# A change to a kernel

A Trainium2 kernel in Tile for eight cores. Each change is traced through the code before it is run; then its result is given, and at the end why.

## The inputs

From the reference program:

~~~python
D_MODEL = 1024
BATCH = 1
SEQ = 256
DEPTH = 1
DEC_BATCH = 1
DEC_SEQ = 1024
PAST_LEN = 256
GRID_W = 64
NA_HEADS = 8
NA_HEAD_DIM = D_MODEL // 16
NA_WIDTH = NA_HEADS * NA_HEAD_DIM
NA_KH = 8
NA_KW = 16
POOL_WINDOWS = (2, 4, 8, 16)
POOL_GROUPS = 4
POOL_WIDTH = D_MODEL // 4
POOL_GROUP_DIM = POOL_WIDTH // POOL_GROUPS
CONV_WIDTH = D_MODEL // 4
CONV_K = 31
N_BRANCH = 3
N_IN = 3 * NA_WIDTH + POOL_WIDTH + 2 * CONV_WIDTH + N_BRANCH * D_MODEL
FFN_HIDDEN = ((8 * D_MODEL + 3 * 256 - 1) // (3 * 256)) * 256
N_MOD = 6
EPS = 1e-6
NEG_INF = -1e30
kernel_name = "hybrid_na_pool_conv_prefix_dit_step"
_drawn_inputs = setup_float32
def setup_float32(seed: int = 0) -> dict:
    key = jax.random.key(0)
    ks = jax.random.split(key, 32)
    def nrm(k, shape, scale):
        return scale * jax.random.normal(k, shape, jnp.float32)
    D = D_MODEL
    kv_shape = (DEC_BATCH, DEPTH, PAST_LEN, NA_HEADS, NA_HEAD_DIM)
    return {
        "x_prompt": nrm(ks[0], (BATCH, SEQ, D), 1.0),
        "x_sample": nrm(ks[1], (DEC_BATCH, DEC_SEQ, D), 1.0),
        "cache_k": nrm(ks[2], kv_shape, 1.0),
        "cache_v": nrm(ks[3], kv_shape, 1.0),
        "c": nrm(ks[4], (DEC_BATCH, D), 1.0),
        "c_ctx": nrm(ks[5], (D,), 1.0),
        "w_mod": nrm(ks[6], (DEPTH, D, N_MOD * D), 0.5 * D ** -0.5),
        "b_mod": nrm(ks[7], (DEPTH, N_MOD * D), 0.02),
        "norm1_g": 1.0 + nrm(ks[8], (DEPTH, D), 0.05),
        "norm2_g": 1.0 + nrm(ks[9], (DEPTH, D), 0.05),
        "w_in": nrm(ks[10], (DEPTH, D, N_IN), D ** -0.5),
        "b_gate": nrm(ks[11], (DEPTH, N_BRANCH * D), 0.02),
        "rpb": nrm(ks[12], (DEPTH, NA_HEADS, 2 * NA_KH - 1, 2 * NA_KW - 1), 0.1),
        "w_oa": nrm(ks[13], (DEPTH, NA_WIDTH, D), NA_WIDTH ** -0.5),
        "w_pool": nrm(ks[14], (DEPTH, POOL_GROUPS, POOL_GROUP_DIM, POOL_GROUP_DIM), POOL_GROUP_DIM ** -0.5),
        "pool_scale": 1.0 + nrm(ks[15], (DEPTH, POOL_WIDTH), 0.05),
        "w_ob": nrm(ks[16], (DEPTH, POOL_WIDTH, D), POOL_WIDTH ** -0.5),
        "w_dw": nrm(ks[17], (DEPTH, CONV_K, CONV_WIDTH), CONV_K ** -0.5),
        "b_dw": nrm(ks[18], (DEPTH, CONV_WIDTH), 0.02),
        "conv_norm_g": 1.0 + nrm(ks[19], (DEPTH, CONV_WIDTH), 0.05),
        "conv_norm_b": nrm(ks[20], (DEPTH, CONV_WIDTH), 0.02),
        "w_oc": nrm(ks[21], (DEPTH, CONV_WIDTH, D), CONV_WIDTH ** -0.5),
        "w_out": nrm(ks[22], (DEPTH, D, D), D ** -0.5),
        "w_gu": nrm(ks[23], (DEPTH, D, 2 * FFN_HIDDEN), D ** -0.5),
        "w_down": nrm(ks[24], (DEPTH, FFN_HIDDEN, D), FFN_HIDDEN ** -0.5),
        "final_g": 1.0 + nrm(ks[25], (D,), 0.05),
    }
def setup_float32(seed=0):
    import zlib
    import numpy as np
    out = dict(_drawn_inputs(seed))
    spreads = {}
    factors = {'cache_k': 6.071,
     'cache_v': 5.044,
     'norm2_g': 3.706,
     'b_gate': 8.0,
     'rpb': 64.0,
     'pool_scale': 7.856,
     'b_dw': 8.0,
     'conv_norm_g': 8.0,
     'conv_norm_b': 33.991}
    for name, (base, spread) in spreads.items():
        noise = np.random.default_rng([zlib.crc32(name.encode()), seed]).standard_normal(out[name].shape)
        drawn = base * np.exp(spread * noise) if base else spread * noise
        out[name] = __import__('jax').numpy.asarray(drawn.astype(out[name].dtype))
    for name, factor in factors.items():
        out[name] = (out[name] * factor).astype(out[name].dtype)
    return out
def setup_inputs():
    return {k: jnp.asarray(v).astype(jnp.bfloat16) for k, v in setup_float32(0).items()}
~~~

## The kernel

This version passes the check below. Parts that the changes do not touch are left out, as marked.

~~~python
import numpy as np
from concourse import bass, mybir
from concourse.masks import make_identity
from concourse.replica_groups import (
    PhysicalAddress,
    get_dma_mask_from_physical,
    logical_to_physical_core_id,
)
from concourse.kernels.custom_comms.mesh import tile_mesh_allgather_device
BF = mybir.dt.bfloat16
F32 = mybir.dt.float32
ALU = mybir.AluOpType
AF = mybir.ActivationFunctionType
AX = mybir.AxisListType
GROUPS = [list(range(8))]
NEG = -1e30
NW = 21
def input_shard_spec():
    eight = ("core_a", "core_b", "hbm")
    return {
        "cache_k": (None, None, None, eight, None),
        "cache_v": (None, None, None, eight, None),
        "rpb": (None, eight, None, None),
    }
# ... lines 25 to 43 left out
def kernel(tc, ins, outs):
    nc = tc.nc
    V, S, G, T = nc.vector, nc.scalar, nc.gpsimd, nc.tensor
# ... lines 47 to 51 left out
    rpad_d = nc.dram_tensor("rpad_d", [15, 128], BF)
# ... lines 53 to 56 left out
    PE = mybir.EngineType.PE
    sync_dep = mybir.DependencyInfo(mybir.DependencyClass.Sync, mybir.DependencyReason.DATA)
    with tc.tile_pool(name="c", bufs=1) as cp, \
         tc.tile_pool(name="w", bufs=NW) as wpool, \
         tc.tile_pool(name="t", bufs=2) as tp, \
         tc.tile_pool(name="ps", bufs=1, space=bass.MemoryType.PSUM) as pp, \
         tc.manual_schedule(engines={PE, mybir.EngineType.Activation, mybir.EngineType.DVE, mybir.EngineType.SP}):
        def mm():
            return pp.tile([128, 512], F32, name="mm", tag="mm", bufs=3)
        def mmb():
            return pp.tile([128, 1024], BF, name="mmb", tag="mm", bufs=3)
        def mm2():
            return pp.tile([128, 1024], F32, name="sp", tag="sp", bufs=2)
        issued = []
        def wload(src, shape, after=None):
            t = wpool.tile(shape, BF, name="wt", tag="w")
            d = nc.sync.dma_start(out=t[:], in_=src)
            if len(issued) >= 3:
                tc.add_manual_dep(d.ins, issued[-3].ins.name, sync_dep, reason="queue depth")
            if after is not None:
                tc.add_manual_dep(d.ins, after.ins.name, sync_dep, reason="exchange first")
            issued.append(d)
            return t
        def win_tile(c0, after=None):
            return wload(w_in[:, c0:c0 + 256].rearrange("(k p) n -> p k n", p=128), [128, 8, 256], after)
        def all_to_all(out, src, name):
            with tc.collective(replica_groups=GROUPS, shared_outs=[out], sems=1, stream=name) as cc:
                inc = cc.remote_dma_broadcast_einops(out, src, remote_sem=cc.sems[0], rearrange="R P S F -> S P R F")
                cc.wait_inc(cc.sems[0], inc, acquire=[out])
                return cc.last_trigger
        cT = cp.tile([128, 2, 8], BF, name="cT")
        S.dma_start(out=cT[:, 0, :], in_=ins["c"][0].rearrange("(p j) -> p j", j=8))
        S.dma_start(out=cT[:, 1, :], in_=ins["c_ctx"][:].rearrange("(p j) -> p j", j=8))
        early = cp.tile([128, 8192], BF, name="early", tag="gat2")
# ... lines 91 to 96 left out
        xc32 = cp.tile([32, 1024], BF, name="xc32")
# ... lines 98 to 102 left out
        idb = cp.tile([128, 128], BF, name="idb")
        make_identity(nc, idb[:])
        mhalf = cp.tile([128, 1], F32, name="mhalf")
        V.memset(mhalf[:], -0.5)
        epsc = cp.tile([128, 1], F32, name="epsc")
        V.memset(epsc[:], 1e-6)
        warm = cp.tile([1, 1], F32, name="warm")
        S.activation(warm[:], epsc[0:1, :], AF.Tanh)
        o256 = cp.tile([128, 128], BF, name="o256")
        V.memset(o256[:], 1.0 / 256)
        o1024 = cp.tile([128, 128], BF, name="o1024")
        V.memset(o1024[:], 1.0 / 1024)
        onef = cp.tile([128, 128], F32, name="onef")
        V.memset(onef[:], 1.0)
        wbd = cp.tile([128, 2, 128], BF, name="wbd")
        V.memset(wbd[:], 0.0)
        rp = cp.tile([15, 128], BF, name="rp")
        V.memset(rp[:], 0.0)
        bb = cp.tile([128, 16, 64], BF, name="bb", tag="bb")
        V.memset(bb[:], 0.0)
        cth = cp.tile([128, 2, 8], F32, name="cth")
        S.activation(cth[:], cT[:], AF.Tanh, scale=0.5)
        vra = cp.tile([56, 128], BF, name="vra")
        S.dma_start(out=vra[0:8, :], in_=ins["norm1_g"][0].rearrange("(a p) -> a p", p=128))
        S.dma_start(out=vra[8:56, :], in_=ins["b_mod"][0].rearrange("(a p) -> a p", p=128))
        sT = cp.tile([128, 2, 8], BF, name="sT")
        V.scalar_tensor_tensor(sT[:], cth[:], 1.0, cT[:], op0=ALU.add, op1=ALU.mult)
        def heat(n):
            w_ = pp.tile([128, 8, 128], BF, name="heat", tag="pt")
            for i in range(n):
                T.transpose(w_[:, i % 8, :], idb[:], idb[:])
        recv = cp.tile([128, 8, 480], BF, name="recv", tag="recv")
        V.memset(recv[64:128, :, :], 0.0)
        heat(32)
        def norm1a(src, n, nm):
            ss = cp.tile([n, 1], F32, name="ss" + nm)
            S.activation(junk[0:n, :], src, AF.Square, accum_out=ss[:])
            return ss
        def norm1(src, dst, n, nm, ss=None):
            ss = norm1a(src, n, nm) if ss is None else ss
            V.tensor_scalar(ss[:], ss[:], 1.0 / 1024, 1e-6, op0=ALU.mult, op1=ALU.add)
            r = cp.tile([n, 1], F32, name="rs" + nm)
            pw_ = G.tensor_tensor(r[:], ss[:], mhalf[0:n, :], op=ALU.pow)
            V.tensor_scalar_mul(dst, src, r[:, 0:1])
            return pw_
        def modcols(wts, nb, name):
            ps = mm()
            for b in range(nb):
                for j in range(8):
                    T.matmul(ps[:, 2 * b:2 * b + 2], wts[b // 2][:, j, 128 * (b % 2):128 * (b % 2) + 128], sT[:, :, j],
                             start=(j == 0), stop=(j == 7))
            m = cp.tile([128, 2 * nb], F32, name=name)
            ev = V.tensor_scalar_mul(m[:], ps[:, 0:2 * nb], 0.5)
            al = cp.tile([128, 8, 2 * nb], F32, name=name + "a")
            tile_mesh_allgather_device(tc, al[:], m[:], "R p f -> S p R f", replica_groups=GROUPS, stream=name)
            return al[:].rearrange("p r (b q) -> p (r b) q", q=2), ev
        def two(v):
            return v.unsqueeze(2).to_broadcast((128, v.shape[1], 2))
# ... lines 161 to 164 left out
        vr = cp.tile([110, 128], BF, name="vr")
        row = 0
        vdmas = []
        for nm in ("norm2_g", "b_gate", "b_dw", "conv_norm_g", "conv_norm_b", "pool_scale"):
# ... lines 169 to 171 left out
        vdmas.append(G.dma_start(out=vr[40:102, :], in_=ins["w_dw"][0].rearrange("k (c p) -> (k c) p", p=128)))
        vdmas.append(G.dma_start(out=vr[102:110, :], in_=ins["final_g"][:].rearrange("(a p) -> a p", p=128)))
        for d in vdmas:
            tc.add_manual_dep(d.ins, pwc.ins.name, sync_dep, reason="later")
# ... lines 176 to 178 left out
        vta = cp.tile([128, 56], F32, name="vta")
        V.tensor_copy(vta[:], pva[:, 0:56])
        bmt = vta[:, 8:56]
        B1 = cp.tile([128, 8], F32, name="B1")
        V.scalar_tensor_tensor(B1[:], bmt[:, 8:16], 1.0, vta[:, 0:8], op0=ALU.add, op1=ALU.mult)
        wq.append(win_tile(256 * 1, ev1))
        hm = cp.tile([128, 2], F32, name="hm")
# ... lines 186 to 188 left out
        kcr = cp.tile([128, 2, 64], BF, name="kcr")
# ... lines 190 to 192 left out
        neg = cp.tile([128, 192], F32, name="neg")
        nc.sync.dma_start(out=neg[:], in_=neg_d[:, :])
        wq.append(win_tile(256 * 4))
        vc = cp.tile([128, 2, 64], BF, name="vc")
# ... lines 197 to 204 left out
        for k0 in (0, 4):
            ph = mmb()
            phs.append(ph)
            for k in range(k0, k0 + 4):
                T.transpose(ph[:, (k - k0) * 128:(k - k0) * 128 + 128], xn[:, 128 * k:128 * k + 128], idb[:])
        phc = mmb()
        for k in range(8):
            T.transpose(phc[:, 32 * k:32 * k + 32], xnc[:, 128 * k:128 * k + 128], idb[0:32, 0:32])
        heat(22)
        s1 = cp.tile([128, 8, 2], F32, name="s1")
        A1 = cp.tile([128, 8, 2], F32, name="A1")
        V.tensor_tensor(A1[:], a1[:, 8:16, :], two(vta[:, 0:8]), op=ALU.mult)
        V.tensor_tensor(A1[:], A1[:], two(B1[:]), op=ALU.add)
        V.tensor_tensor(s1[:], a1[:, 0:8, :], two(bmt[:, 0:8]), op=ALU.add)
        for k in range(4):
            a, b = (k, k + 4)
            o = 128 * k
            V.tensor_scalar(hT[:, a, 32:160], phs[0][:, o:o + 128], A1[:, a, 0:1], s1[:, a, 0:1], op0=ALU.mult, op1=ALU.add)
            S.activation(hT[:, b, 32:160], phs[1][:, o:o + 128], AF.Identity, scale=A1[:, b, 0:1], bias=s1[:, b, 0:1])
        hc = cp.tile([128, 8, 32], F32, name="hc", tag="th")
        V.tensor_tensor(hc[:], phc[:, 0:256].rearrange("p (k n) -> p k n", k=8), A1[:, :, 1:2].to_broadcast((128, 8, 32)), op=ALU.mult)
        V.tensor_tensor(hT[:, :, 160:192], hc[:], s1[:, :, 1:2].to_broadcast((128, 8, 32)), op=ALU.add)
        send = cp.tile([64, 8, 480], BF, name="send", tag="send")
        def qkv(t):
            ps = mm()
            pv2 = ps[:, 0:320].rearrange("p (b n) -> p b n", b=2)
            for b in range(2):
# ... lines 232 to 235 left out
            for h in range(2):
                dst = send[:, h0 + h:h0 + h + 3:2, o:o + 160]
                s_ = pv2[64 * h:64 * h + 64, :, :]
                ev = S.mul(dst, s_, 0.125) if t < 2 else S.copy(dst, s_)
            return ev
        norm1(xh, xnh, 64, "h", ssh)
# ... lines 242 to 247 left out
        for i, c in enumerate((0, 16, 192, 208)):
            q = 1 - i % 2
            dst = hT[:, :, c:c + 16]
            V.tensor_tensor(dst, phv[:, :, 16 * i:16 * i + 16], A1[:, :, q:q + 1].to_broadcast((128, 8, 16)), op=ALU.mult)
            V.tensor_tensor(dst, dst, s1[:, :, q:q + 1].to_broadcast((128, 8, 16)), op=ALU.add)
        V.tensor_scalar_mul(hT[:, :, 0:32], hT[:, :, 0:32], hm[:, 0:1])
        V.tensor_scalar_mul(hT[:, :, 192:224], hT[:, :, 192:224], hm[:, 1:2])
# ... lines 255 to 258 left out
        vt = cp.tile([128, 110], F32, name="vt")
        V.tensor_copy(vt[:], pv[:, 0:110])
        V.tensor_scalar_mul(vt[:, 8:32], vt[:, 8:32], 0.5)
        V.tensor_scalar_mul(vt[:, 34:38], vt[:, 34:38], 0.5)
        V.tensor_scalar_mul(vt[:, 40:102], vt[:, 40:102], 0.5)
        arena = cp.tile([128, 8192], BF, name="arena", tag="gat1")
        dg = arena[:, 0:3968].rearrange("p (k n) -> p k n", k=31)
        gt = arena[:, 4096:7936].rearrange("p (k n) -> p k n", k=24)
        for k0 in range(0, 31, 8):
            n = min(8, 31 - k0)
            G.tensor_tensor(dg[:, k0:k0 + n, :], idb[:].unsqueeze(1).to_broadcast((128, n, 128)),
                            vt[:, 41 + 2 * k0:40 + 2 * (k0 + n):2].unsqueeze(2).to_broadcast((128, n, 128)), op=ALU.mult)
        kcT = cp.tile([128, 256], BF, name="kcT")
        V.memset(kcT[64:128, :], 0.0)
# ... lines 273 to 278 left out
        all_to_all(recv[0:64, :, :], send[:], "qkv")
        gorder = [4, 5, 6, 7, 8, 9, 10, 11, 0, 1, 2, 3]
        wg = {gorder[0]: win_tile(2304 + 256 * gorder[0], sent)}
        wc[0] = win_tile(1536)
        wg[gorder[1]] = win_tile(2304 + 256 * gorder[1])
        for g in range(4):
            h = g % 2
            nc.sync.dma_start(out=wbd[64 * h:64 * h + 64, g // 2, 64 * h:64 * h + 64], in_=ins["w_pool"][0, g])
        rc = cp.tile([128, 2, 160], F32, name="rc")
        nc.sync.dma_start(out=rc[:], in_=rc_d[bass.ds(pid, 1), :, :, :].rearrange("o p c t -> (o p) c t"))
        wg.update({t: win_tile(2304 + 256 * t) for t in gorder[2:8]})
        wob = wload(ins["w_ob"][0].rearrange("(k p) n -> p k n", p=128), [128, 2, 1024])
        woc = wload(ins["w_oc"][0].rearrange("(k p) n -> p k n", p=128), [128, 2, 1024])
        for t in gorder[8:]:
            wg[t] = win_tile(2304 + 256 * t)
        wm2 = wload(wmod[:, bass.ds(pid * 512 + 2048, 256)].rearrange("(p j) n -> p j n", j=8), [128, 8, 256])
        wm3 = wload(wmod[:, bass.ds(pid * 512 + 2304, 256)].rearrange("(p j) n -> p j n", j=8), [128, 8, 256])
        woa = [wload(ins["w_oa"][0][256 * i:256 * i + 256, :].rearrange("(k p) n -> p k n", p=128), [128, 2, 1024]) for i in range(2)]
        wo = [wload(ins["w_out"][0][:, 256 * t:256 * t + 256].rearrange("(k p) n -> p k n", p=128), [128, 8, 256]) for t in range(4)]
        flip = cp.tile([128, 128], BF, name="flip")
        V.tensor_copy(flip[:], neg[:, 64:192])
        V.tensor_tensor(bb[:], bb[:], neg[:, 0:64].unsqueeze(1).to_broadcast((128, 16, 64)), op=ALU.add)
        bbi = cp.tile([128, 10, 64], BF, name="bbi")
        V.tensor_copy(bbi[:, 0:9, :], bb[:, 3:12, :])
# ... lines 303 to 305 left out
        def proj224(w):
            ps = mm()
            o = ps[:, 0:448].rearrange("p (b n) -> p b n", b=2)
            for b in range(2):
                for k in range(8):
                    T.matmul(o[:, b, :], w[:, k, 128 * b:128 * b + 128], hT[:, k, :], start=(k == 0), stop=(k == 7))
            return o
# ... lines 313 to 315 left out
        th = cp.tile([128, 2, 224], F32, name="th", tag="th")
        S.activation(th[:], cg, AF.Tanh, scale=0.5)
        hw = cp.tile([128, 2, 224], BF, name="hw")
        for (a, o, n) in segs:
            V.scalar_tensor_tensor(hw[:, :, o:o + n], th[:, :, a:a + n], 1.0, ca[:, :, a:a + n], op0=ALU.add, op1=ALU.mult)
        kvo = cp.tile([32, 1024], BF, name="kvo", tag="kvo")
        def new_kv():
            pkv = mmb()
            for kind in range(2):
                for h in range(8):
                    o = 512 * kind + 64 * h
                    c = 160 * (kind + 1) + 128
                    T.transpose(pkv[0:32, o:o + 64], send[:, h, c:c + 32], idb[0:64, 0:64])
            S.copy(kvo[:], pkv[0:32, :])
        xT = cp.tile([128, 8, 160], BF, name="xT", tag="xT")
        def residual():
            for k0 in (0, 4):
                ph = mmb()
                for k in range(k0, k0 + 4):
                    o = (k - k0) * 160
                    cs = slice(128 * k, 128 * k + 128)
                    T.transpose(ph[:, o:o + 128], xl[:, cs], idb[:])
                    T.transpose(ph[:, o + 128:o + 160], xc32[:, cs], idb[0:32, 0:32])
                S.copy(xT[:, k0:k0 + 4, :].rearrange("p k n -> p (k n)"), ph[:, 0:640])
        def gate(t):
            ps = mm()
            for b in range(2):
                for k in range(8):
                    T.matmul(ps[:, 160 * b:160 * b + 160], wg[t][:, k, 128 * b:128 * b + 128], hT[:, k, 32:192], start=(k == 0), stop=(k == 7))
            for b in range(2):
                i = 2 * t + b
                S.activation(gt[:, i, :], ps[:, 160 * b:160 * b + 160], AF.Tanh, scale=0.5, bias=vt[:, 8 + i:9 + i])
        def pool_mix():
            s2 = cp.tile([128, 2, 224], F32, name="s2")
            G.tensor_tensor(s2[:, :, 0:223], pw[:, :, 0:223], pw[:, :, 1:224], op=ALU.add)
            s4 = cp.tile([128, 2, 224], F32, name="s4")
            G.tensor_tensor(s4[:, :, 0:221], s2[:, :, 0:221], s2[:, :, 2:223], op=ALU.add)
            s8 = cp.tile([128, 224], F32, name="s8")
            G.tensor_tensor(s8[:, 0:217], s4[:, 1, 0:217], s4[:, 1, 4:221], op=ALU.add)
            s16 = cp.tile([128, 224], F32, name="s16")
            G.tensor_tensor(s16[:, 0:209], s8[:, 0:209], s8[:, 8:217], op=ALU.add)
            po_ = cp.tile([128, 2, 160], F32, name="po_")
            for (o, n, c) in ((16, 128, 0), (176, 32, 128)):
                for g, w in enumerate((2, 4, 8, 16)):
                    ph = slice(64 * (g % 2), 64 * (g % 2) + 64)
                    i = o - w // 2
                    s_ = (s2[ph, 0, i:i + n], s4[ph, 0, i:i + n], s8[ph, i:i + n], s16[ph, i:i + n])[g]
                    G.tensor_tensor(po_[ph, g // 2, c:c + n], s_, rc[ph, g // 2, c:c + n], op=ALU.mult)
            pl = cp.tile([128, 2, 160], BF, name="pl")
            for (o, n, c) in ((16, 128, 0), (176, 32, 128)):
                G.tensor_tensor(pl[:, :, c:c + n], po_[:, :, c:c + n], pw[:, :, o:o + n], op=ALU.subtract)
            return pl
        acc = cp.tile([128, 2, 192], F32, name="acc")
        acc2 = cp.tile([128, 192], F32, name="acc2")
        def conv0(ks):
            for k in ks:
                a = acc2[:] if k % 2 else acc[:, 0, :]
                w = vt[:, 40 + 2 * k:41 + 2 * k]
                if k == 0:
                    V.tensor_scalar(a, hw[:, 0, 1:193], w, vt[:, 32:33], op0=ALU.mult, op1=ALU.add)
                elif k == 1:
                    V.tensor_scalar(a, hw[:, 0, 2:194], w, None, op0=ALU.mult)
                else:
                    V.scalar_tensor_tensor(a, hw[:, 0, k + 1:k + 193], w, a, op0=ALU.mult, op1=ALU.add)
                if k == 30:
                    V.tensor_tensor(acc[:, 0, :], acc[:, 0, :], acc2[:], op=ALU.add)
        def conv1():
            ps = mm()
            for k in range(31):
                T.matmul(ps[:, 0:192], dg[:, k, :], hw[:, 1, k + 1:k + 193], start=(k == 0), stop=(k == 30))
            S.activation(acc[:, 1, :], ps[:, 0:192], AF.Identity, bias=vt[:, 33:34])
        vtok = cp.tile([128, 10, 64], BF, name="vtok")
        vcx = cp.tile([128, 3, 256], BF, name="vcx")
        for i in range(3):
            V.tensor_copy(vcx[:, i, :].rearrange("p (r n) -> p r n", r=8), recv[:, :, 160 * i + 128:160 * i + 160])
        pvv = mmb()
        for r in range(8):
            T.transpose(pvv[:, 64 * r:64 * r + 64], recv[0:64, r, 320:448], idb[0:64, 0:64])
# ... lines 394 to 396 left out
        osend = cp.tile([128, 8, 64], BF, name="osend")
        csend = cp.tile([32, 8, 64], BF, name="csend")
        def scores(r):
            sp = mm2()
            if r < 8:
                edge = r in (0, 1, 6, 7)
                j0 = (0, 0, 0, 1, 2, 3, 4, 4)[r]
                nl = 512 if edge else 640
                q = recv[:, r, 0:128]
                bias = bb[:, 2 * j0 - 2 * r + 7:2 * j0 - 2 * r + 15, :] if edge else bbi[:, 0:8, :]
                T.matmul(sp[:, nl:nl + 256], q, kcT[:], start=True, stop=True)
                T.matmul(sp[:, 0:512], q, recv[:, j0:j0 + 4, 160:288], start=True, stop=False)
                if not edge:
                    T.matmul(sp[:, 512:640], q, recv[:, j0 + 4, 160:288], start=True, stop=False)
                    T.matmul(sp[:, 512:640], flip[:], bbi[:, 8:10, :].rearrange("p a b -> p (a b)"), start=False, stop=True)
                T.matmul(sp[:, 0:512], flip[:], bias.rearrange("p a b -> p (a b)"), start=False, stop=True)
                n = nl + 256
                kb = [(128 * i, vtok[:, j0 + i, :]) for i in range(nl // 128)]
                kb += [(nl + 128 * i, vc[:, i, :]) for i in range(2)]
            else:
                a = r - 8
                n = 256
                T.matmul(sp[:, 0:256], vcx[:, 0, 128 * a:128 * a + 128], vcx[:, 1, :], start=True, stop=True)
                kb = [(128 * i, vtok[:, 8 + i, :]) for i in range(2)]
            mx = tp.tile([128, 1], F32, name="mx")
            V.tensor_reduce(mx[:], sp[:, 0:n], axis=AX.X, op=ALU.max, negate=True)
            p = tp.tile([128, 896], BF, name="p")
            sm = tp.tile([128, 1], F32, name="sm", bufs=3)
            S.activation(p[:, 0:n], sp[:, 0:n], AF.Exp, bias=mx[:], accum_out=sm[:])
            return r, p, sm, kb
        def turn(st):
            r, p, sm, kb = st
            pt = pp.tile([128, 8, 128], BF, name="pt", tag="pt")
            for i, (c, _) in enumerate(kb):
                T.transpose(pt[:, i, :], p[:, c:c + 128], idb[:])
            pts = tp.tile([128, 7, 128], BF, name="pts")
            nk = len(kb)
            S.copy(pts[:, 0:nk, :], pt[:, 0:nk, :])
            return r, pts, sm, kb
        def weigh(st):
            r, pts, sm, kb = st
            po = mm()
            for i, (c, v) in enumerate(kb):
                T.matmul(po[:, 0:64], pts[:, i, :], v, start=(i == 0), stop=(i == len(kb) - 1))
            ri = tp.tile([128, 1], F32, name="ri", bufs=3)
            V.reciprocal(ri[:], sm[:])
            if r < 8:
                return V.tensor_scalar_mul(osend[:, r, :], po[:, 0:64], ri[:])
            else:
                for i in range(4):
                    ps_ = slice(32 * i, 32 * i + 32)
                    V.tensor_scalar_mul(csend[:, 4 * (r - 8) + i, :], po[ps_, 0:64], ri[ps_, :])
        zb = cp.tile([128, 2, 160], BF, name="zb")
        def pool_out():
            ps = mm()
            for b in range(2):
                T.matmul(ps[:, 160 * b:160 * b + 160], wbd[:, b, :], pl[:, b, :], start=True, stop=True)
            for b in range(2):
                S.mul(zb[:, b, :], ps[:, 160 * b:160 * b + 160], vt[:, 38 + b:39 + b])
        hb = cp.tile([128, 2, 160], BF, name="hb")
        xc = cp.tile([128, 2, 160], F32, name="xc")
        xq = cp.tile([128, 2, 160], BF, name="xq")
        def conv_cast():
            S.copy(hb[:, :, 0:128], acc[:, :, 0:128])
            S.copy(hb[:, :, 128:160], acc[:, :, 160:192])
        def conv_mean():
            pmean = mm()
            for b in range(2):
                T.matmul(pmean[:, 0:160], o256[:], hb[:, b, :], start=(b == 0), stop=(b == 1))
            for (a, c, n) in ((0, 0, 128), (160, 128, 32)):
                V.tensor_tensor(xc[:, :, c:c + n], acc[:, :, a:a + n], pmean[:, c:c + n].unsqueeze(1).to_broadcast((128, 2, n)), op=ALU.subtract)
            S.activation(xq[:], xc[:], AF.Square)
        dl = cp.tile([128, 128], F32, name="dl")
        dc = cp.tile([32, 32], F32, name="dc")
        def conv_var():
            pvar = mm()
            for (q, c, n) in ((0, 0, 128), (1, 128, 32)):
                for b in range(2):
                    T.matmul(pvar[0:n, q:q + 1], xq[:, b, c:c + n], o256[:, 0:1], start=(b == 0), stop=(b == 1))
            for (q, n, d) in ((0, 128, dl), (1, 32, dc)):
                v = cp.tile([n, 1], F32, name=f"cv{q}")
                V.tensor_scalar(v[:], pvar[0:n, q:q + 1], 1e-6, None, op0=ALU.add)
                r = cp.tile([n, 1], F32, name=f"cr{q}")
                G.tensor_tensor(r[:], v[:], mhalf[0:n, :], op=ALU.pow)
                V.tensor_scalar_mul(d[:], idb[0:n, 0:n], r[:])
        sc = cp.tile([128, 2, 160], BF, name="sc")
        def conv_out():
            prv = mm()
            T.matmul(prv[:, 0:128], onef[:], dl[:], start=True, stop=True)
            T.matmul(prv[:, 128:160], onef[0:32, :], dc[:], start=True, stop=True)
            yn = cp.tile([128, 2, 160], F32, name="yn")
            tn = cp.tile([128, 2, 160], F32, name="tn")
            V.tensor_tensor(xc[:], xc[:], prv[:, 0:160].unsqueeze(1).to_broadcast((128, 2, 160)), op=ALU.mult)
            for b in range(2):
                V.tensor_scalar(yn[:, b, :], xc[:, b, :], vt[:, 34 + b:35 + b], vt[:, 36 + b:37 + b], op0=ALU.mult, op1=ALU.add)
            S.activation(tn[:], yn[:], AF.Tanh)
            V.scalar_tensor_tensor(sc[:], tn[:], 1.0, yn[:], op0=ALU.add, op1=ALU.mult)
        tbc = cp.tile([128, 8, 160], BF, name="tbc", tag="tbc")
        def pair(ps):
            return ps[:, 0:320].rearrange("p (m n) -> p m n", m=2)
        def side(b, m0):
            w, y = ((wob, zb), (woc, sc))[b]
            ps = mm()
            for m in (m0, m0 + 1):
                for k in range(2):
                    T.matmul(pair(ps)[:, m - m0, :], w[:, k, 128 * m:128 * m + 128], y[:, k, :], start=(k == 0), stop=(k == 1))
            g_ = gt[:, 8 + 8 * b + m0:10 + 8 * b + m0, :]
            if b == 0:
                V.scalar_tensor_tensor(tbc[:, m0:m0 + 2, :], g_, 1.0, pair(ps), op0=ALU.add, op1=ALU.mult)
            else:
                t3 = tp.tile([128, 2, 160], BF, name="t3", bufs=2)
                V.scalar_tensor_tensor(t3[:], g_, 1.0, pair(ps), op0=ALU.add, op1=ALU.mult)
                V.tensor_tensor(tbc[:, m0:m0 + 2, :], tbc[:, m0:m0 + 2, :], t3[:], op=ALU.add)
        hg1 = cp.tile([128, 8, 2], F32, name="hg1")
        s2_ = cp.tile([128, 8, 2], F32, name="s2_")
        A2 = cp.tile([128, 8, 2], F32, name="A2")
        g2 = cp.tile([128, 8, 2], F32, name="g2")
        def mod2(a2):
            V.tensor_tensor(hg1[:], a2[:, 0:8, :], two(bmt[:, 16:24]), op=ALU.add)
            V.tensor_tensor(s2_[:], a2[:, 8:16, :], two(bmt[:, 24:32]), op=ALU.add)
            V.tensor_tensor(A2[:], a2[:, 16:24, :], two(bmt[:, 32:40]), op=ALU.add)
            V.tensor_tensor(g2[:], a2[:, 24:32, :], two(bmt[:, 40:48]), op=ALU.add)
            V.tensor_scalar_mul(hg1[:], hg1[:], 0.5)
            V.scalar_tensor_tensor(A2[:], A2[:], 1.0, two(vt[:, 0:8]), op0=ALU.add, op1=ALU.mult)
        yrec = cp.tile([128, 8, 64], BF, name="yrec")
        crec = cp.tile([32, 8, 64], BF, name="crec")
        order = [8, 9, 0, 1, 2, 3, 4, 5, 6, 7]
        st = scores(order[0])
        prev = None
        for i, r in enumerate(order):
            nxt = scores(order[i + 1]) if i < 9 else None
            conv0(range(5 * i, min(31, 5 * i + 5)))
            if i == 0:
                conv1()
            if i == 8:
                conv_mean()
                a2, _ = modcols([wm2, wm3], 4, "m2")
            if i == 6:
                pool_out()
            if 1 <= i <= 8:
                gate(gorder[i - 1])
            if i == 1:
                pw = cp.tile([128, 2, 224], F32, name="pw")
                pin = proj224(wc[0])
                for (a, o, n) in segs:
                    S.copy(pw[:, :, o:o + n], pin[:, :, a:a + n])
                pl = pool_mix()
            if i == 9:
                side(0, 0)
                conv_var()
            if prev is not None:
                weigh(prev)
            if i == 2:
                all_to_all(crec[:], csend[:], "oc")
            prev = turn(st)
            st = nxt
            if i == 7:
                conv_cast()
            if i == 8:
                gate(gorder[8])
        side(0, 2)
        side(0, 4)
        sent = weigh(prev)
        all_to_all(yrec[:], osend[:], "o")
        conv_out()
        side(0, 6)
        gate(gorder[9])
        for m0 in range(0, 8, 2):
            side(1, m0)
        gate(gorder[10])
        mod2(a2)
        gate(gorder[11])
        residual()
        new_kv()
        chunks = ((0, 0, 64), (0, 64, 64), (1, 128, 32))
        dl2 = cp.tile([1, 1], F32, name="dl2")
        S.activation(dl2[:], gt[0:1, 7, 0:1], AF.Square)
        S.activation(dl2[:], dl2[:], AF.Sqrt)
        yT = cp.tile([128, 4, 160], BF, name="yT")
        def turn_ctx():
            py = mmb()
            for k in range(4):
                T.transpose(py[:, 32 * k:32 * k + 32], crec[:, 2 * k:2 * k + 2, :].rearrange("p h d -> p (h d)"), idb[0:32, 0:32])
            S.copy(yT[:, :, 128:160], py[:, 0:128].rearrange("p (k n) -> p k n", k=4))
        def turn_lat():
            for k0 in (0, 2):
                py = mmb()
                for k in (k0, k0 + 1):
                    T.transpose(py[:, 128 * (k - k0):128 * (k - k0) + 128], yrec[:, 2 * k:2 * k + 2, :].rearrange("p h d -> p (h d)"), idb[:])
                src = py[:, 0:256].rearrange("p (k n) -> p k n", k=2)
                if k0:
                    S.copy(yT[:, k0:k0 + 2, 0:128], src)
                else:
                    V.tensor_copy(yT[:, k0:k0 + 2, 0:128], src)
        mg = cp.tile([128, 8, 160], BF, name="mg", tag="mg")
        def merge(ci):
            q, c, n = chunks[ci]
            ps = mm()
            pv_ = ps[:, 0:8 * n].rearrange("p (m n) -> p m n", m=8)
            for m in range(8):
                for k in range(4):
                    T.matmul(pv_[:, m, :], woa[k // 2][:, k % 2, 128 * m:128 * m + 128], yT[:, k, c:c + n], start=(k == 0), stop=(k == 3))
            ta = tp.tile([128, 8, 64], BF, name="ta", bufs=2)
            V.scalar_tensor_tensor(ta[:, :, 0:n], gt[:, 0:8, c:c + n], 1.0, pv_, op0=ALU.add, op1=ALU.mult)
            V.tensor_tensor(mg[:, :, c:c + n], ta[:, :, 0:n], tbc[:, :, c:c + n], op=ALU.add)
        xm = cp.tile([128, 8, 160], F32, name="xm")
        sx = cp.tile([128, 2048], BF, name="sx", tag="send")
        xsq = sx[:, 0:1280].rearrange("p (m n) -> p m n", m=8)
        zrow = sx[0:1, 1280:1792]
        V.memset(zrow, 0.0)
        h2 = cp.tile([128, 8, 160], BF, name="h2")
        def wout(ci, h):
            q, c, n = chunks[ci]
            ps = mm()
            for m in range(4 * h, 4 * h + 4):
                for k in range(8):
                    T.matmul(ps[:, n * (m % 4):n * (m % 4) + n], wo[m // 2][:, k, 128 * (m % 2):128 * (m % 2) + 128], mg[:, k, c:c + n], start=(k == 0), stop=(k == 7))
            for m in range(4 * h, 4 * h + 4):
                V.scalar_tensor_tensor(xm[:, m, c:c + n], ps[:, n * (m % 4):n * (m % 4) + n], hg1[:, m, q:q + 1], xT[:, m, c:c + n], op0=ALU.mult, op1=ALU.add)
            S.activation(xsq[:, 4 * h:4 * h + 4, c:c + n], xm[:, 4 * h:4 * h + 4, c:c + n], AF.Square)
        def rstd(ci, nm):
            q, c, n = chunks[ci]
            pss = mm() if nm == "n2" else pp.tile([128, 512], F32, name="pss", tag="pt")
            for m in range(8):
                T.matmul(pss[0:n, 0:1], xsq[:, m, c:c + n], o1024[:, 0:1], start=(m == 0), stop=(m == 7))
            v = cp.tile([n, 1], F32, name=f"{nm}v{ci}")
            S.activation(v[:], pss[0:n, 0:1], AF.Sqrt, bias=epsc[0:n, :])
            r = cp.tile([n, 1], F32, name=f"{nm}r{ci}")
            V.reciprocal(r[:], v[:])
            return r
        def sumsq(ci):
            q, c, n = chunks[ci]
            pss = mm()
            for m in range(8):
                T.matmul(pss[:, 0:n], o1024[:], xsq[:, m, c:c + n], start=(m == 0), stop=(m == 7))
            r = cp.tile([128, n], F32, name=f"n2r{ci}")
            S.activation(r[:], pss[:, 0:n], AF.Sqrt, bias=epsc[:])
            V.reciprocal(r[:], r[:])
            return r
        def norm2(ci, d):
            q, c, n = chunks[ci]
            for h in range(2):
                ms = slice(4 * h, 4 * h + 4)
                xr = tp.tile([128, 4, 64], F32, name="xr", bufs=2)
                V.tensor_tensor(xr[:, :, 0:n], xm[:, ms, c:c + n], d[:].unsqueeze(1).to_broadcast((128, 4, n)), op=ALU.mult)
                for m in range(4 * h, 4 * h + 4):
                    if m % 2:
                        V.tensor_scalar(h2[:, m, c:c + n], xr[:, m % 4, 0:n], A2[:, m, q:q + 1], s2_[:, m, q:q + 1], op0=ALU.mult, op1=ALU.add)
                    else:
                        S.activation(h2[:, m, c:c + n], xr[:, m % 4, 0:n], AF.Identity, scale=A2[:, m, q:q + 1], bias=s2_[:, m, q:q + 1])
        turn_ctx()
        merge(2)
        turn_lat()
        wout(2, 0)
        merge(0)
        wout(2, 1)
        merge(1)
        d2 = sumsq(2)
        wout(0, 0)
        wout(0, 1)
        norm2(2, d2)
        wout(1, 0)
        d0 = sumsq(0)
        wout(1, 1)
        gu = cp.tile([128, 22, 160], BF, name="gu", tag="recv")
        wgu = ins["w_gu"][0]
        def ffn_mm(pab, ws, c, n):
            for (w, o) in ws:
                for b in range(2):
                    for k in range(8):
                        T.matmul(pab[:, o + 160 * b + c:o + 160 * b + c + n], w[:, k, 128 * b:128 * b + 128], h2[:, k, c:c + n], start=(k == 0), stop=(k == 7))
        def glu(t, pab):
            sl = tp.tile([128, 320], F32, name="sl")
            S.activation(sl[:], pab[:, 0:320], AF.Silu)
            V.tensor_tensor(gu[:, 2 * t:2 * t + 2, :].rearrange("p b n -> p (b n)"), sl[:], pab[:, 512:832], op=ALU.mult)
        ND = 3
        wd = []
        accs = []
        def open_acc():
            for _ in chunks:
                ps = mm()
                T.matmul(ps[:], zrow[:, 0:128], zrow, start=True, stop=False)
                accs.append(ps)
        def down(t, ci):
            q, c, n = chunks[ci]
            pv_ = accs[ci][:, 0:8 * n].rearrange("p (m n) -> p m n", m=8)
            for m in range(8):
                for k in range(2):
                    T.matmul(pv_[:, m, :], wd[t][:, k, 128 * m:128 * m + 128], gu[:, 2 * t + k, c:c + n],
                             start=False, stop=(t == 10 and m == 7 and k == 1))
        for t in range(11):
            wa = wload(wgu[:, 256 * t:256 * t + 256].rearrange("(k p) n -> p k n", p=128), [128, 8, 256], sent if t == 0 else None)
            wb = wload(wgu[:, 2816 + 256 * t:2816 + 256 * t + 256].rearrange("(k p) n -> p k n", p=128), [128, 8, 256])
            wd.append(wload(ins["w_down"][0][256 * t:256 * t + 256, :].rearrange("(k p) n -> p k n", p=128), [128, 2, 1024]))
            if t == 0:
                first = (wa, wb)
                continue
            pab = mm2()
            ws = ((wa, 0), (wb, 512))
            if t == 1:
                pab0 = mm2()
                ws0 = ((first[0], 0), (first[1], 512))
                ffn_mm(pab0, ws0, 128, 32)
                norm2(0, d0)
# ... lines 701 to 708 left out
                ffn_mm(pab, ws, 64, 64)
            else:
                ffn_mm(pab, ws, 0, 160)
            glu(t, pab)
            if t == 1:
                open_acc()
            if t - 1 < ND:
                for ci in range(3):
                    down(t - 1, ci)
        S.activation(dl2[:], gu[0:1, 21, 159:160], AF.Square)
        S.activation(dl2[:], dl2[:], AF.Sqrt)
        xo = cp.tile([128, 8, 160], BF, name="xo", tag="mg")
        xg = cp.tile([128, 8, 160], BF, name="xg", tag="xT")
        def finish(ci):
            q, c, n = chunks[ci]
            for t in range(ND, 11):
                down(t, ci)
            pv_ = accs[ci][:, 0:8 * n].rearrange("p (m n) -> p m n", m=8)
            for h in range(2):
                ms = slice(4 * h, 4 * h + 4)
                for m in range(4):
                    V.scalar_tensor_tensor(xo[:, 4 * h + m, c:c + n], pv_[:, 4 * h + m, :], g2[:, 4 * h + m, q:q + 1], xm[:, 4 * h + m, c:c + n], op0=ALU.mult, op1=ALU.add)
                S.activation(xsq[:, ms, c:c + n], xo[:, ms, c:c + n], AF.Square)
                V.tensor_tensor(xg[:, ms, c:c + n], xo[:, ms, c:c + n], vt[:, 102 + 4 * h:106 + 4 * h].unsqueeze(2).to_broadcast((128, 4, n)), op=ALU.mult)
        def last(ci):
            q, c, n = chunks[ci]
            ss = rstd(ci, "n3")
            yo = cp.tile([n, 1024], BF, name=f"yo{ci}", tag=("yo", "bb", "tbc")[ci])
            for h in range(2):
                pt = pp.tile([128, 2048], BF, name="ptl", tag="sp", bufs=2)
                for m in range(4):
                    T.transpose(pt[0:n, 128 * m:128 * m + 128], xg[:, 4 * h + m, c:c + n], idb[:])
                if h:
                    S.mul(yo[:, 512:1024], pt[0:n, 0:512], ss[:, 0:1])
                else:
                    V.tensor_scalar_mul(yo[:, 0:512], pt[0:n, 0:512], ss[:, 0:1])
            yos.append(yo)
        yos = []
# ... lines 747 to 752 left out
        ga = cp.tile([128, 8192], BF, name="ga", tag="gat2")
        gb = cp.tile([128, 4096], BF, name="gb", tag="gat1")
# ... lines 755 to 761 left out
        with tc.collective(replica_groups=GROUPS, shared_outs=[ga[:], gb[:]], sems=4, stream="out") as cc:
            for arm in tc.SwitchCoreId([mybir.EngineType.Pool, mybir.EngineType.SP]):
# ... lines 764 to 774 left out
                if rank == 0:
                    for i, (src, dst, n) in enumerate(parts):
                        cc.wait_inc(cc.sems[i], total, acquire=[dst])
                        if i == 0:
                            for kind in range(2):
                                nc.sync.dma_start(out=outs[2 + kind][0, 0].rearrange("(s p) h d -> p s (h d)", p=128),
                                                  in_=dst[:, :, 512 * kind:512 * kind + 512])
                        elif i == 3:
                            nc.sync.dma_start(out=outs[0][0].rearrange("(s p) d -> p s d", p=128), in_=dst)
                        else:
# ... lines 785 to 787 left out
~~~

## The check

Each version is built for the chip and then run in the instruction-level simulator with its race detector on. The run must end, and the outputs must be finite and agree with the reference within bounds. A version can fail by a data race, a semaphore race, a deadlock, NaN or inf, wrong values, a read of memory that it has not written, or a refusal by the build. The simulator fills memory that was never written with NaN and refuses most reads of bytes that still belong to an earlier tile. Tile gives a tile its slot at its first write; tiles of one tag take their slots in the order in which the code first writes them, while other ready work may be reordered; a deadlock over slots is found when the kernel is built.

## Change 1, to the kernel above

~~~diff
--- before.py
+++ after.py
@@ -328,8 +328,8 @@
                     T.transpose(pkv[0:32, o:o + 64], send[:, h, c:c + 32], idb[0:64, 0:64])
             S.copy(kvo[:], pkv[0:32, :])
         xT = cp.tile([128, 8, 160], BF, name="xT", tag="xT")
-        def residual():
-            for k0 in (0, 4):
+        def residual(ks):
+            for k0 in ks:
                 ph = mmb()
                 for k in range(k0, k0 + 4):
                     o = (k - k0) * 160
@@ -368,17 +368,25 @@
         acc = cp.tile([128, 2, 192], F32, name="acc")
         acc2 = cp.tile([128, 192], F32, name="acc2")
         def conv0(ks):
+            a = acc[:, 0, :]
             for k in ks:
-                a = acc2[:] if k % 2 else acc[:, 0, :]
                 w = vt[:, 40 + 2 * k:41 + 2 * k]
                 if k == 0:
                     V.tensor_scalar(a, hw[:, 0, 1:193], w, vt[:, 32:33], op0=ALU.mult, op1=ALU.add)
-                elif k == 1:
-                    V.tensor_scalar(a, hw[:, 0, 2:194], w, None, op0=ALU.mult)
                 else:
                     V.scalar_tensor_tensor(a, hw[:, 0, k + 1:k + 193], w, a, op0=ALU.mult, op1=ALU.add)
-                if k == 30:
-                    V.tensor_tensor(acc[:, 0, :], acc[:, 0, :], acc2[:], op=ALU.add)
+        def conv0_pool(k0, first):
+            pr = cp.tile([128, 6, 192], F32, name="pr", tag="xm")
+            h_ = hw[:, 0, k0 + 1:k0 + 193]
+            win = bass.AP(tensor=h_.tensor, offset=h_.offset, ap=[list(h_.ap[0]), [1, 6], [1, 192]])
+            G.tensor_tensor(pr[:], win, vt[:, 40 + 2 * k0:51 + 2 * k0:2].unsqueeze(2).to_broadcast((128, 6, 192)), op=ALU.mult)
+            G.tensor_tensor(pr[:, 0:3, :], pr[:, 0:3, :], pr[:, 3:6, :], op=ALU.add)
+            G.tensor_tensor(pr[:, 0, :], pr[:, 0, :], pr[:, 1, :], op=ALU.add)
+            if first:
+                G.tensor_tensor(acc2[:], pr[:, 0, :], pr[:, 2, :], op=ALU.add)
+            else:
+                G.tensor_tensor(pr[:, 0, :], pr[:, 0, :], pr[:, 2, :], op=ALU.add)
+                G.tensor_tensor(acc2[:], acc2[:], pr[:, 0, :], op=ALU.add)
         def conv1():
             ps = mm()
             for k in range(31):
@@ -457,15 +465,16 @@
         xc = cp.tile([128, 2, 160], F32, name="xc")
         xq = cp.tile([128, 2, 160], BF, name="xq")
         def conv_cast():
-            S.copy(hb[:, :, 0:128], acc[:, :, 0:128])
-            S.copy(hb[:, :, 128:160], acc[:, :, 160:192])
+            G.tensor_tensor(acc[:, 0, :], acc[:, 0, :], acc2[:], op=ALU.add)
+            G.tensor_copy(hb[:, :, 0:128], acc[:, :, 0:128])
+            G.tensor_copy(hb[:, :, 128:160], acc[:, :, 160:192])
         def conv_mean():
             pmean = mm()
             for b in range(2):
                 T.matmul(pmean[:, 0:160], o256[:], hb[:, b, :], start=(b == 0), stop=(b == 1))
             for (a, c, n) in ((0, 0, 128), (160, 128, 32)):
                 V.tensor_tensor(xc[:, :, c:c + n], acc[:, :, a:a + n], pmean[:, c:c + n].unsqueeze(1).to_broadcast((128, 2, n)), op=ALU.subtract)
-            S.activation(xq[:], xc[:], AF.Square)
+            G.tensor_tensor(xq[:], xc[:], xc[:], op=ALU.mult)
         dl = cp.tile([128, 128], F32, name="dl")
         dc = cp.tile([32, 32], F32, name="dc")
         def conv_var():
@@ -525,49 +534,55 @@
         prev = None
         for i, r in enumerate(order):
             nxt = scores(order[i + 1]) if i < 9 else None
-            conv0(range(5 * i, min(31, 5 * i + 5)))
+            conv0(range(4 * i, min(19, 4 * i + 4)))
             if i == 0:
+                conv0_pool(19, True)
+                conv0_pool(25, False)
                 conv1()
-            if i == 8:
-                conv_mean()
-                a2, _ = modcols([wm2, wm3], 4, "m2")
-            if i == 6:
-                pool_out()
-            if 1 <= i <= 8:
-                gate(gorder[i - 1])
             if i == 1:
+                gate(gorder[0])
                 pw = cp.tile([128, 2, 224], F32, name="pw")
                 pin = proj224(wc[0])
                 for (a, o, n) in segs:
                     S.copy(pw[:, :, o:o + n], pin[:, :, a:a + n])
                 pl = pool_mix()
+            if 2 <= i <= 8:
+                gate(gorder[i - 1])
+            if i == 5:
+                pool_out()
+                conv_cast()
+            if i == 6:
+                conv_mean()
+            if i == 7:
+                conv_var()
+                side(0, 0)
+            if i == 8:
+                a2, _ = modcols([wm2, wm3], 4, "m2")
+                conv_out()
             if i == 9:
-                side(0, 0)
-                conv_var()
+                side(0, 2)
+                side(0, 4)
             if prev is not None:
                 weigh(prev)
             if i == 2:
                 all_to_all(crec[:], csend[:], "oc")
             prev = turn(st)
             st = nxt
-            if i == 7:
-                conv_cast()
             if i == 8:
                 gate(gorder[8])
-        side(0, 2)
-        side(0, 4)
+        side(0, 6)
+        side(1, 0)
         sent = weigh(prev)
         all_to_all(yrec[:], osend[:], "o")
-        conv_out()
-        side(0, 6)
+        side(1, 2)
+        side(1, 4)
+        side(1, 6)
         gate(gorder[9])
-        for m0 in range(0, 8, 2):
-            side(1, m0)
+        residual((0,))
         gate(gorder[10])
+        gate(gorder[11])
+        residual((4,))
         mod2(a2)
-        gate(gorder[11])
-        residual()
-        new_kv()
         chunks = ((0, 0, 64), (0, 64, 64), (1, 128, 32))
         dl2 = cp.tile([1, 1], F32, name="dl2")
         S.activation(dl2[:], gt[0:1, 7, 0:1], AF.Square)
@@ -599,7 +614,7 @@
             ta = tp.tile([128, 8, 64], BF, name="ta", bufs=2)
             V.scalar_tensor_tensor(ta[:, :, 0:n], gt[:, 0:8, c:c + n], 1.0, pv_, op0=ALU.add, op1=ALU.mult)
             V.tensor_tensor(mg[:, :, c:c + n], ta[:, :, 0:n], tbc[:, :, c:c + n], op=ALU.add)
-        xm = cp.tile([128, 8, 160], F32, name="xm")
+        xm = cp.tile([128, 8, 160], F32, name="xm", tag="xm")
         sx = cp.tile([128, 2048], BF, name="sx", tag="send")
         xsq = sx[:, 0:1280].rearrange("p (m n) -> p m n", m=8)
         zrow = sx[0:1, 1280:1792]
@@ -616,7 +631,7 @@
             S.activation(xsq[:, 4 * h:4 * h + 4, c:c + n], xm[:, 4 * h:4 * h + 4, c:c + n], AF.Square)
         def rstd(ci, nm):
             q, c, n = chunks[ci]
-            pss = mm() if nm == "n2" else pp.tile([128, 512], F32, name="pss", tag="pt")
+            pss = pp.tile([128, 512], F32, name="pss", tag="pt")
             for m in range(8):
                 T.matmul(pss[0:n, 0:1], xsq[:, m, c:c + n], o1024[:, 0:1], start=(m == 0), stop=(m == 7))
             v = cp.tile([n, 1], F32, name=f"{nm}v{ci}")
@@ -656,8 +671,9 @@
         wout(0, 1)
         norm2(2, d2)
         wout(1, 0)
+        wout(1, 1)
         d0 = sumsq(0)
-        wout(1, 1)
+        new_kv()
         gu = cp.tile([128, 22, 160], BF, name="gu", tag="recv")
         wgu = ins["w_gu"][0]
         def ffn_mm(pab, ws, c, n):
~~~

### Trace

1. The hunks, in the diff's order.
 - `residual(ks)`: takes the list of `k0`; touches `ph` (tag "mm") and `xT`.
 - `conv0`: a single accumulator `acc[:, 0, :]`, with no `acc2`.
 - `conv0_pool`: new, on `G`; touches `pr` (tag "xm"), `acc2`, `hw`, `vt`.
 - `conv_cast` moves to `G` and folds in `acc2`; the square in `conv_mean` moves to `G`.
 - The attention loop: new trips for the pool output, conv and sides; `conv0` now runs over 19 taps.
 - After the loop: `residual` is split and `new_kv()` is removed from before `chunks`.
 - `xm` gains `tag="xm"`.
 - `rstd`: always tag "pt".
 - `wout(1, 1)` moves before `sumsq(0)`, and `new_kv()` is placed after it; it reads `send` (tag "send") and writes `pkv` (tag "mm") and `kvo`.

2. Are all 31 taps covered once? `range(4 * i, min(19, 4 * i + 4))` gives 0–3 at i=0, 8–11 at i=2, 16–18 at i=4, and `range(20, 19)`, empty, at i=5. `conv0_pool(19, True)` covers 19–24 and `conv0_pool(25, False)` covers 25–30. The weights for k0=19 are columns 78 to 88 in steps of 2, six of them, and tap k's column is 40+2k, so 78 is tap 19. For k0=25 they are 90 to 100. All 31 taps are covered once.

3. Does the hand-built window stay inside `hw`? Its partition entry comes from `h_.ap[0]`, followed by `[1, 6], [1, 192]`. Element (j, x) is column k0+1+j+x. For k0=25 the last is 26+5+191 = 222, inside the 224 columns of that half. The operand is only read, so overlapping rows do no harm. Its later dims step elements along the partition, as the Trainium skill's SBUF page requires. All operands of `G` here are in SBUF.

4. Does the halving sum keep all six products? `pr[0:3] += pr[3:6]` leaves three sums, then 0 takes 1, then 2 is added. The first call writes `acc2`; the second adds into it. `acc2` is therefore written before it is read. The GPSIMD page warns that Pool instructions do not order different Q7 cores; here each core reads partitions it owns itself, and Tile tracks the tiles anyway.

5. Can tag "xm" hold three tiles in one slot? Each `pr` is 6·192·4 = 4608 bytes and `xm` is 8·160·4 = 5120. The first writes occur as pr, pr, xm. The first `pr` is last read within the first call, the second within the second call, and `xm` is first written in `wout(2, 0)`. No `pr` reader follows, so this closes.

6. Is `conv_cast` at i=5 late enough? `acc[:, 0, :]` gets its last tap (18) at i=4, `acc[:, 1, :]` is written in `conv1` at i=0, and `acc2` at i=0. `conv_mean` at i=6 reads `hb` and `acc`; `conv_var` at i=7 reads `xq`; `conv_out` at i=8 reads `dl`, `dc`, `xc` and writes `sc`. Every reader follows its writer in the code, so Tile orders them. Pool takes no PSUM operand: the `conv_mean` square reads `xc`, which is in SBUF.

7. Do the sides read gates already written? `gorder` is 4..11, then 0..3. `gate(gorder[0])` runs at i=1 and `gate(gorder[i - 1])` at i=2..8, so tiles 4..11 are done by i=8, that is `gt` columns 8..23. `side(0, 0)` at i=7 needs columns 8–9 (i=1) and `zb` from `pool_out` at i=5. `side(0, 6)` needs columns 14–15 (i=4). `side(1, 6)` needs 22–23 (i=8) and `sc` from `conv_out` at i=8. Each `side(0, m0)` precedes `side(1, m0)`, so `tbc` is written before it is added to. `gate(gorder[8])` to `gate(gorder[11])` all run before `merge(2)`, which reads `gt[:, 0:8]`.

8. Does tag "mm", three slots, run dry? From the attention loop up to `new_kv()`, each `ps`, `po`, `pmean`, `pvar`, `prv` and `ph` is evacuated by an S or V instruction right behind its matmuls. The three `accs` are taken later, in `open_acc`, after `new_kv()`'s `pkv` is copied out by `S.copy(kvo[:], ...)`. On that tag alone there is no cycle. The `rstd` change alters nothing, since only "n3" is ever passed among the printed calls.

9. Does `new_kv()` still find its source? It runs `T.transpose(pkv[0:32, o:o + 64], send[:, h, c:c + 32], ...)`, 16 reads of `send`. `send` is `cp.tile([64, 8, 480], BF, name="send", tag="send")` in pool "c" with `bufs=1`. The other tile of that tag is `sx = cp.tile([128, 2048], BF, name="sx", tag="send")`. Its first write is `V.memset(zrow, 0.0)`, just after `sx` is defined, before `turn_ctx()`. Before the change `new_kv()` was written ahead of `chunks`, so every read of `send` preceded that memset. After it, the reads come after `wout(1, 1)` and `sumsq(0)`, well behind the memset.

10. Can `sx` take the slot all the same? A slot is freed by the release of its tile, which depends on all the tile's accessors. The accessors of `send` now include the 16 transposes of the late `new_kv()`. With one slot, the memset needs that release, so it needs those transposes complete.

11. Can the transposes run ahead of the memset? PE and DVE are both in `tc.manual_schedule(engines={PE, ... DVE, ...})`, so their instructions keep the written order. On DVE, the memset stands before `merge(2)`'s `V.scalar_tensor_tensor(ta...)` and `V.tensor_tensor(mg[:, :, c:c + n], ...)`. On PE, `wout(2, 0)`'s matmuls read `mg[:, k, c:c + n]` and stand before `new_kv()`. Hence: memset waits for the transposes; the transposes stand behind `wout(2, 0)`'s matmuls; those need `mg`; `mg` is written on DVE behind the memset. The cycle is closed.

12. Is there a second path to the same end? `sumsq(0)` on PE reads `xsq`, a view of `sx`, and also stands before `new_kv()`. `xsq` is written by `S.activation(xsq[...])`, which needs `sx` in its slot. Even with the memset aside, PE would wait for data in a tile whose slot waits for a later PE instruction. No spare slot exists, because `bufs=1`.

13. Could it instead show as a read of another tile's bytes? That would need `sx` to take the slot while `send` still has a reader. The release waits for every accessor, so the slot is never handed over early. The failure is a wait that cannot end.

14. Remaining places: `xT` is written by `residual((0,))` and `residual((4,))` before `wout(2, 0)`. `mod2(a2)` follows the `modcols` of i=8 and precedes the first use of `hg1`. The lines that use `kvo` are not printed in full. None of this alters step 11.

15. Weighing: the tap split, the window, the new order of conv and sides and the tag "xm" all close. The single fault is the move of `new_kv()` behind the first write of `sx`, which shares the only slot of tag "send". It is independent of timing, since both queues are in fixed order. The forecast is a deadlock over slots, found when the kernel is built.

Verdict before the run: it deadlocks (chance of passing: 3 in 100).

### Result

The version deadlocked.

~~~text
concourse.bass_interp.DeadlockException: Deadlock detected!
Tile gb_3130 (needed by I-3132, InstRemoteDMABroadcastHostgenTriggerAnt from kernel.py::778) is waiting for a slot of tag 'gat1' of pool 'c' (bufs=1); all of that tag's slots are held by arena_455.
Tile sx_1442 (needed by I-1443, InstMemset from kernel.py::621) is waiting for a slot of tag 'send' of pool 'c' (bufs=1); all of that tag's slots are held by send_348.
Tile wt_2375 (needed by I-2376, InstDMACopy from kernel.py::73) is waiting for a slot of tag 'w' of pool 'w' (bufs=21); all of that tag's slots are held by wt_1850, wt_1852, wt_1854, wt_1856, wt_1858, wt_1860, wt_2153, wt_2155, wt_2157, wt_2243, wt_2245, wt_2247, wt_2333, wt_2335, wt_2337, wt_549, wt_551, wt_553, wt_555, wt_557, wt_559.
If the tiles on a line above must be live at the same time, raise bufs= for their tag or give some of them another tag.
Core 0, ins I-1485, InstTensorScalarPtr from kernel.py::615 deadlocked waiting for instruction I-1443, InstMemset from kernel.py::621 to start in instruction I-1485
Core 0, ins I-1486, InstTensorTensor from kernel.py::616 deadlocked waiting for instruction I-1485, InstTensorScalarPtr from kernel.py::615 to complete in instruction I-1486
Core 0, ins I-1490, InstTensorCopy from kernel.py::605 deadlocked waiting for instruction I-1486, InstTensorTensor from kernel.py::616 to start in instruction I-1490
Core 0, ins I-1496, InstMatmult from kernel.py::628 deadlocked waiting for instruction I-1486, InstTensorTensor from kernel.py::616 to complete in instruction I-1496
Core 0, ins I-1497, InstMatmult from kernel.py::628 deadlocked waiting for instruction I-1486, InstTensorTensor from kernel.py::616 to complete in instruction I-1497
Core 0, ins I-1497, InstMatmult from kernel.py::628 deadlocked waiting for instruction I-1496, InstMatmult from kernel.py::628 to start in instruction I-1497
[cut]
~~~

## Trying a fix

Steps 9 to 11 found this fault: `sx_1442`, needed by memset I-1443, waits for `send_348`, and the wout matmul I-1496 (line 628) waits for I-1486 of `merge`. The cut message's 'gat1' and 'w' lines follow from it. A repair must put `new_kv()` before that memset.

~~~diff
--- before.py
+++ after.py
@@ -584,4 +584,5 @@
         residual((4,))
         mod2(a2)
+        new_kv()
         chunks = ((0, 0, 64), (0, 64, 64), (1, 128, 32))
         dl2 = cp.tile([1, 1], F32, name="dl2")
@@ -674,5 +675,4 @@
         wout(1, 1)
         d0 = sumsq(0)
-        new_kv()
         gu = cp.tile([128, 22, 160], BF, name="gu", tag="recv")
         wgu = ins["w_gu"][0]
~~~

The 16 transposes now stand before the memset and before every PE instruction that needs `mg` or `xsq`, so `send` is released and `sx` gets its slot. No tile is added; `pkv` takes one of three "mm" slots and is copied out at once. What remains is a fault in the Pool taps, the tag "xm" or the new loop order that the deadlock hid; the printed lines show none. Chance of passing: 88 in 100.

The patched version passed the check.

The run confirms that the earlier `new_kv()` cures the deadlock; the patched version was not run on a chip. It gives up only the late place of `new_kv()`. "A repair must put `new_kv()` before that memset" is too strong: `sx` could get a slot of its own, if SBUF has the room, and `new_kv()` could then stay late; that was not run.

## Why change 1 failed

The rule, from the code and the message: a `bufs=1` slot passes on only after the old tile's last reader, which must not stand behind work that needs the new tile. Before the change, `new_kv()` stood ahead of `chunks`, so its reads of `send` preceded the memset in the code and every `wout` matmul on PE. That order kept the waits from closing a cycle.

On a chip. The build stops while the instructions are being ordered, so no program exists and nothing reaches a chip.

The trace in hindsight. The forecast was right. Step 11 decided it, and it holds. The message prints its chain up to the matmuls; the transposes' own wait is not among the printed lines.

Step 12's second path holds too, and `sumsq(2)` meets it earlier than `sumsq(0)`. It was a second way into the deadlock by the same move; the patched version lacks it, since `new_kv()` now precedes `wout(2, 0)`. Recounted and standing: 16 reads of `send`, taps 0 to 18 plus 19 to 30, last window column 222, 4608 and 5120 bytes. Step 14 leaves the users of `kvo` open; the result does not turn on them.

To carry over. When a read of a tile moves later, check whether another tile of the same single-slot tag is first written before it, and whether instructions ahead of the read on a manually scheduled engine depend on that write or on what stands behind it.
